# A change to a kernel

A Trainium2 kernel in raw Bass. Each change is traced through the code before it is run; then its result is given, and at the end why.

## The inputs

From the reference program:

~~~python
D_MODEL = 2048
BATCH = 1
SEQ = 256
DEPTH = 1
MEM_LEN = 256
HEAD_DIM = 128
D_MIX = D_MODEL
N_MOBA_HEADS = D_MIX // 2 // HEAD_DIM
MOBA_WIDTH = N_MOBA_HEADS * HEAD_DIM
N_MEM_HEADS = 4
MEM_WIDTH = N_MEM_HEADS * HEAD_DIM
POOL_WIDTH = D_MIX - MOBA_WIDTH - MEM_WIDTH
POOL_WINDOWS = (2, 4, 8, 16)
N_POOL_GROUPS = len(POOL_WINDOWS)
POOL_GROUP_DIM = POOL_WIDTH // N_POOL_GROUPS
MOBA_BLOCK = 256
MOBA_TOPK = 3
QUERY_CHUNK = 32
EPS = 1e-6
IN_SIZES = (MOBA_WIDTH, MOBA_WIDTH, MOBA_WIDTH, MOBA_WIDTH,
            POOL_WIDTH, POOL_WIDTH,
            MEM_WIDTH, MEM_WIDTH)
D_IN = sum(IN_SIZES)
IN_OFFSETS = [int(o) for o in np.cumsum(IN_SIZES)[:-1]]
kernel_name = "hybrid_moba_pool_memory_layer"
_drawn_inputs = setup_inputs
def setup_inputs(seed: int = 0) -> dict:
    key = jax.random.key(seed)
    ks = jax.random.split(key, 11)
    f32 = jnp.float32
    x = jax.random.normal(ks[0], (BATCH, SEQ, D_MODEL), f32)
    mem = jax.random.normal(ks[1], (BATCH, MEM_LEN, D_MODEL), f32)
    norm_g = 1.0 + 0.02 * jax.random.normal(ks[2], (DEPTH, D_MODEL), f32)
    mem_norm_g = 1.0 + 0.02 * jax.random.normal(ks[3], (DEPTH, D_MODEL), f32)
    w_in = jax.random.normal(ks[4], (DEPTH, D_MODEL, D_IN), f32) * D_MODEL ** -0.5
    w_mem_kv = jax.random.normal(ks[5], (DEPTH, D_MODEL, 2 * MEM_WIDTH), f32) * D_MODEL ** -0.5
    w_pool = jax.random.normal(ks[6], (DEPTH, N_POOL_GROUPS, POOL_GROUP_DIM, POOL_GROUP_DIM), f32) * POOL_GROUP_DIM ** -0.5
    pool_scale = 1.0 + 0.1 * jax.random.normal(ks[7], (DEPTH, POOL_WIDTH), f32)
    w_out = jax.random.normal(ks[8], (DEPTH, D_MIX, D_MODEL), f32) * D_MIX ** -0.5
    final_norm_g = 1.0 + 0.02 * jax.random.normal(ks[9], (D_MODEL,), f32)
    return {"x": x, "mem": mem, "norm_g": norm_g, "mem_norm_g": mem_norm_g,
            "w_in": w_in, "w_mem_kv": w_mem_kv, "w_pool": w_pool,
            "pool_scale": pool_scale, "w_out": w_out, "final_norm_g": final_norm_g}
def setup_inputs(seed=0):
    import zlib
    import numpy as np
    out = dict(_drawn_inputs(seed))
    spreads = {}
    factors = {'norm_g': 7.001, 'mem_norm_g': 8.0, 'final_norm_g': 2.789}
    for name, (base, spread) in spreads.items():
        noise = np.random.default_rng([zlib.crc32(name.encode()), seed]).standard_normal(out[name].shape)
        drawn = base * np.exp(spread * noise) if base else spread * noise
        out[name] = __import__('jax').numpy.asarray(drawn.astype(out[name].dtype))
    for name, factor in factors.items():
        out[name] = (out[name] * factor).astype(out[name].dtype)
    return out
~~~

## The kernel

This version passes the check below. Parts that the changes do not touch are left out, as marked.

~~~python
from contextlib import ExitStack
import concourse.bass as bass
from concourse import mybir
F32 = mybir.dt.float32
F32R = mybir.dt.float32r
ALU = mybir.AluOpType
ACT = mybir.ActivationFunctionType
AX = mybir.AxisListType
P = 128
D = 2048
S = 256
M = 256
HD = 128
KT = D // P
COLS = 512
NF = COLS // P
# ... lines 17 to 29 stand in the diff
GROUPS = OUT0 + D // COLS
LAST = GROUPS - 1
PIECES = GROUPS * PPG
TOKENS_ON_ROWS = (MV, V0, V1)
CAUSAL_JOBS = {V1: 0, GA0: 1}
MEM_JOB = GM
JOBS = (V1, GA0, GM)
# ... lines 37 to 39 left out
def build(nc, x, mem, norm_g, mem_norm_g, w_in, w_mem_kv, w_pool, pool_scale, w_out, final_g, out):
    with ExitStack() as ctx:
        def sb(name, shape, dt=F32, stack=ctx):
            return stack.enter_context(nc.sbuf_tensor(name, shape, dt))
        def sem(name):
            return ctx.enter_context(nc.semaphore(name))
        w_raw = sb("w_raw", [P, RAW, TPP, COLS])
        w_hi = sb("w_hi", [P, SPLIT, TPP, COLS], F32R)
        w_lo = sb("w_lo", [P, SPLIT, TPP, COLS], F32R)
        early = ExitStack()
        xT = sb("xT", [P, KT, 2, S], F32R, early)
        early.close()
        w_end = sb("w_end", [P, SPLIT, 2, TPP, COLS], F32R)
        early = ExitStack()
        mem_nat = sb("mem_nat", [P, TH, D], F32, early)
        x_nat = sb("x_nat", [P, TH, D], F32, early)
        early.close()
        yT = sb("yT", [P, KT, 2, S], F32R)
        early = ExitStack()
        memT = sb("memT", [P, KT, 2, S], F32R, early)
        early.close()
        early = ExitStack()
        qT = sb("qT", [P, 2 * NF, S], F32, early)
        kT = sb("kT", [P, 2 * NF, S], F32, early)
        early.close()
        x_res = sb("x_res", [P, TH, D])
        early = ExitStack()
        qmT = sb("qmT", [P, NF, S], F32, early)
        early.close()
        v = sb("v", [P, TH, 2 * COLS])
        fg = sb("fg", [P, D])
        mkT = sb("mkT", [P, NF, S])
        mv = sb("mv", [P, TH, COLS])
        early = ExitStack()
        probs = sb("probs", [P, NF, 2 * S], F32, early)
        probsT = sb("probsT", [P, NF, 2 * S], F32, early)
        early.close()
        early = ExitStack()
        u_pad = sb("u_pad", [P, NF, PAD + S], F32, early)
        sum_a = sb("sum_a", [P, NF, PAD + S], F32, early)
        sum_b = sb("sum_b", [P, NF, PAD + S], F32, early)
        early.close()
        early = ExitStack()
        squares = sb("squares", [P, D], F32, early)
        kept = ExitStack()
        diag = sb("diag", [P, TH, P], F32, kept)
        mem_rstd = sb("mem_rstd", [P, 1, M], F32, kept)
        kept.close()
        end_scaled = sb("end_scaled", [P, TH, COLS], F32, early)
        early.close()
        probs_end = sb("probs_end", [P, 2 * NF, 2 * S])
        att = sb("att", [P, 2, NF, S])
        part_b = sb("part_b", [P, NF, S])
        gate = sb("gate", [P, NF, S])
# ... lines 94 to 101 stand in the diff
        sums = sb("sums", [P, NF, 2])
        rsum = sb("rsum", [P, NF, 2])
# ... lines 104 to 119 stand in the diff
        hi_done = sem("hi_done")
        lo_done = sem("lo_done")
        piece_used = sem("piece_used")
# ... lines 123 to 128 stand in the diff
        ms_ready = sem("ms_ready")
        rstd_ready = sem("rstd_ready")
        table_loaded = sem("table_loaded")
        scaled = sem("scaled")
        diag_ready = sem("diag_ready")
        spread = sem("spread")
        spread_read = sem("spread_read")
# ... lines 136 to 138 left out
        turned_lo = sem("turned_lo")
# ... lines 140 to 154 left out
        y_ready = sem("y_ready")
        y_hi = sem("y_hi")
        y_lo = sem("y_lo")
        summed = sem("summed")
        sq_done = sem("sq_done")
        weighted = sem("weighted")
# ... lines 161 to 170 stand in the diff
        x_dram = x[0].rearrange("(h p) d -> h p d", p=P)
        out_dram = out[0].rearrange("(h p) d -> h p d", p=P)
        def bank0(g):
            return 4 * (g % 2)
        def halves_of(n):
            if LAST * PPG <= n < LAST * PPG + SPLIT:
                return w_end[:, n % SPLIT, 0], w_end[:, n % SPLIT, 1]
            return w_hi[:, n % SPLIT], w_lo[:, n % SPLIT]
        def pieces_to_split(n):
            ahead = n - (LAST * PPG - SPLIT)
            if ahead < 0:
                return range(n + SPLIT, n + SPLIT + 1)
            return range(min(n + SPLIT + ahead, PIECES), min(n + SPLIT + ahead + 2, PIECES))
        block = ctx.enter_context(nc.Block())
# ... lines 185 to 196 stand in the diff
                sp.dma_start(w_raw[:, a], kv_dram[1, a]).then_inc(landed[a], 16)
            with sp.Fori(0, OUT0 - Q0) as g:
                for a in range(PPG):
                    sp.wait_ge(lo_done, g * PPG + (PPG + a + 1))
                    sp.dma_start(w_raw[:, a], in_dram[bass.ds(g, 1), a].rearrange("g p t c -> p (g t) c")
                                 ).then_inc(landed[a], 16)
            with sp.Fori(0, GROUPS - OUT0) as g:
                for a in range(PPG):
                    sp.wait_ge(lo_done, g * PPG + ((OUT0 - 1) * PPG + a + 1))
                    sp.dma_start(w_raw[:, a], out_w_dram[bass.ds(g, 1), a].rearrange("g p t c -> p (g t) c")
                                 ).then_inc(landed[a], 16)
            for h in range(TH):
                for i in range(3):
                    c = slice(i * COLS, (i + 1) * COLS)
                    sp.wait_ge(finished_dve, 3 * h + i + 1)
                    sp.dma_start(out_dram[h, :, c], x_res[:, h, c]).then_inc(stored, 16)
                sp.wait_ge(finished_act, h + 1)
                sp.dma_start(out_dram[h, :, D - COLS:], end_scaled[:, h]).then_inc(stored, 16)
            sp.wait_ge(stored, 16 * 4 * TH)
        @block.gpsimd
        def _(pool):
            pool.memset(ones[:, :], 1.0).then_inc(ones_ready, 1)
            pool.memset(ident[:, :], 0.0).then_inc(pool_self, 1)
            pool.memset(mask[:, :], 0.0).then_inc(pool_self, 1)
            pool.memset(power[:, :], -0.5).then_inc(consts_ready, 1)
            pool.wait_ge(pool_self, 2)
            pool.affine_select(out=ident[:, :], in_=ident[:, :], compare_op=ALU.not_equal, fill=1.0, base=0,
# ... lines 224 to 229 left out
            for i, w in enumerate(WINDOWS):
                pool.memset(inv_cnt[:, i, w - 1:], 1.0 / w).then_inc(consts_ready, 1)
            for i in range(2):
                pool.wait_ge(ms_ready, i + 1)
                pool.tensor_tensor(rstd_in[:, i], ms_in[:, i], power[:, :], ALU.pow).then_inc(rstd_ready, 1)
            pool.wait_ge(evacuated, MK + 1)
            pool.wait_ge(spread_read, 1)
            pool.tensor_tensor(mkT[:, :, :], mkT[:, :, :], mem_rstd[:, :, :].to_broadcast([P, NF, M]),
                               ALU.mult).then_inc(mk_scaled, 1)
# ... lines 239 to 241 left out
            for i, g in enumerate(GATES):
                pool.wait_ge(gate_tanh, i + 1)
                pool.wait_ge(att_ready, 2 * (i + 1))
                pool.tensor_tensor(gate[:, :, :], gate[:, :, :], att[:, i % 2], ALU.mult).then_inc(gate_att, 1)
            pool.wait_ge(fg_landed, 16)
            for g in range(OUT0, LAST):
                c = (g - OUT0) * COLS
                pool.wait_ge(sq_done, TH * (g - OUT0 + 1))
                for h in range(TH):
                    pool.tensor_tensor(x_res[:, h, c:c + COLS], x_res[:, h, c:c + COLS], fg[:, c:c + COLS],
# ... lines 252 to 258 stand in the diff
                for kt in kts:
                    for h in range(TH):
                        c = kt % 2 * S + h * P
                        t = pe.transpose(ps[:, bank + kt // 2 % 4, c:c + P], nat[:, h, kt * P:(kt + 1) * P], ident[:, :])
                    if kt % 2:
                        t.then_inc(turned, 1)
            def rows_are_features(n, moving):
                hi, lo = halves_of(n)
# ... lines 267 to 272 stand in the diff
                                  stop=(kt == KT - 1), skip_group_check=True)
                        m = pe.matmul(acc[:, 0:S], lo[:, t, f * P:(f + 1) * P], moving[:, kt, 0],
                                      start=False, stop=(kt == KT - 1), skip_group_check=True)
                m.then_inc(piece_used, 1)
            def rows_are_tokens(n, stationary, halves=range(TH)):
                hi, lo = halves_of(n)
                g, a = divmod(n, PPG)
                for t in range(TPP):
                    kt = a * TPP + t
                    for h in halves:
                        acc = ps[:, bank0(g) + h, :]
                        tok = slice(h * P, (h + 1) * P)
                        pe.matmul(acc, stationary[:, kt, 0, tok], hi[:, t, :], start=(kt == 0), stop=False)
                        pe.matmul(acc, stationary[:, kt, 0, tok], lo[:, t, :], start=False, stop=False)
                        m = pe.matmul(acc, stationary[:, kt, 1, tok], hi[:, t, :], start=False, stop=(kt == KT - 1))
                return m
            def scores(g, pair):
                for f in range(2 * pair, 2 * pair + 2):
                    b = bank0(g + 1) + f
                    if g == MEM_JOB:
                        pe.wait_ge(mk_scaled, 1)
                        for h in range(TH):
                            m = pe.matmul(ps[:, b, h * M:(h + 1) * M], qmT[:, f, h * P:(h + 1) * P], mkT[:, f, :],
                                          start=True, stop=True)
                    else:
                        head = NF * CAUSAL_JOBS[g] + f
                        pe.matmul(ps[:, b, 0:P], qT[:, head, 0:P], kT[:, head, 0:P], start=True, stop=True)
                        m = pe.matmul(ps[:, b, P:P + S], qT[:, head, P:S], kT[:, head, :], start=True, stop=True)
                m.then_inc(scores_ready, 1)
            def turn_probs(g, pair):
                pe.wait_ge(probs_ready, 2 * JOBS.index(g) + pair + 1)
                for f in range(2 * pair, 2 * pair + 2):
                    b = bank0(g + 1) + f
                    if g == MEM_JOB:
                        for h in range(TH):
                            for k in range(TH):
                                m = pe.transpose(ps[:, b, k * S + h * P:k * S + (h + 1) * P],
                                                 probs_end[:, f, h * M + k * P:h * M + (k + 1) * P], ident[:, :])
                    else:
                        for c in range(3):
                            m = pe.transpose(ps[:, b, c * P:(c + 1) * P], probs[:, f, c * P:(c + 1) * P], ident[:, :])
                m.then_inc(probs_turned, 1)
            def weigh_values(g, pair):
                pe.wait_ge(probsT_ready, 2 * JOBS.index(g) + pair + 1)
                for f in range(2 * pair, 2 * pair + 2):
                    b = bank0(g + 1) + f
                    if g == MEM_JOB:
                        for k in range(TH):
                            m = pe.matmul(ps[:, b, 0:S], mv[:, k, f * HD:(f + 1) * HD],
                                          probs_end[:, NF + f, k * S:(k + 1) * S], start=(k == 0), stop=(k == 1))
                    else:
                        c = (NF * CAUSAL_JOBS[g] + f) * HD
                        pe.matmul(ps[:, b, 0:S], v[:, 0, c:c + HD], probsT[:, f, 0:S], start=True, stop=False)
                        m = pe.matmul(ps[:, b, P:S], v[:, 1, c:c + HD], probsT[:, f, S:S + P],
                                      start=False, stop=True)
                m.then_inc(pv_done, 1)
# ... lines 329 to 340 stand in the diff
                    pe.wait_ge(evacuated, g - 1)
                if a == 0 and g >= OUT0 + 2:
                    pe.wait_ge(summed, g - 1 - OUT0)
                if a == 0 and g - 1 in BRANCHES:
# ... lines 345 to 361 stand in the diff
                        m.then_inc(half_used, 1)
                elif g >= OUT0:
                    rows_are_tokens(n, yT).then_inc(piece_used, 1)
                elif g in TOKENS_ON_ROWS:
# ... lines 366 to 377 stand in the diff
                    m.then_inc(spread, 1)
# ... lines 379 to 387 stand in the diff
                        pe.wait_ge(evacuated, g)
                        scores(g, 0)
                        scores(g, 1)
                    if a == 4:
                        turn_probs(g, 0)
                    if a == 5:
                        turn_probs(g, 1)
                        weigh_values(g, 0)
                    if a == 6:
                        weigh_values(g, 1)
                if g == GP and a == 5:
                    pe.wait_ge(wp_landed, 16)
                    pe.wait_ge(pooled_ready, NF)
# ... lines 401 to 419 stand in the diff
                    act.wait_ge(squared, 2 * i + h)
                act.activation(squares[:, :], nat[:, h, :], ACT.Square,
# ... lines 422 to 431 stand in the diff
                act.wait_ge(max_ready, j + 1)
                for f in range(2 * pair, 2 * pair + 2):
                    for h in range(TH):
                        c, w = (h * M, M) if g == MEM_JOB else (h * P, P + h * P)
                        dst = probs_end if g == MEM_JOB else probs
                        m = act.activation(dst[:, f, c:c + w], ps[:, bank0(g + 1) + f, c:c + w], ACT.Exp,
                                           bias=nmax[:, f, h:h + 1], accum_out=sums[:, f, h:h + 1])
                m.then_inc(exp_done, 1)
            def copy_probsT(g, pair):
# ... lines 441 to 444 left out
                w = 2 * S if g == MEM_JOB else S + P
                b = bank0(g + 1) + 2 * pair
                dst = probs_end[:, NF + 2 * pair:NF + 2 * pair + 2] if g == MEM_JOB else probsT[:, 2 * pair:2 * pair + 2]
                act.activation(dst[:, :, 0:w], ps[:, b:b + 2, 0:w], ACT.Copy).then_inc(probsT_ready, 1)
            def copy_att(g, pair):
                j = JOBS.index(g)
                act.wait_ge(pv_done, 2 * j + pair + 1)
                if g == MEM_JOB:
                    act.wait_ge(y_ready, 2)
# ... lines 454 to 466 stand in the diff
                g, a = divmod(n, PPG)
                if a == PPG - 1 and g < OUT0 and g not in TOKENS_ON_ROWS:
                    act.wait_ge(piece_used, n + 1)
                    if g >= 1:
                        act.wait_ge(evacuated, g)
                    if g - 1 in GATES:
# ... lines 473 to 492 stand in the diff
                    if a == 0:
                        exps(g, 0)
                        exps(g, 1)
                    if a == 4:
                        copy_probsT(g, 0)
                    if a == 5:
# ... lines 499 to 502 left out
                if g == GA1 and a == 2:
                    act.wait_ge(scores_ready, 4)
                    for h in range(TH):
                        act.dma_start(x_res[:, h], x_dram[h]).then_inc(res_landed, 16)
                    act.dma_start(fg[:, :], final_g.rearrange("(a d) -> a d", a=1).partition_broadcast(P)
                                  ).then_inc(fg_landed, 16)
                if g == GP and a == 5:
                    act.wait_ge(mixed, 1)
# ... lines 511 to 517 stand in the diff
                    act.wait_ge(evacuated, g + 1)
                    act.activation(part_b[:, :, :], gate[:, :, :], ACT.Tanh).then_inc(gate_tanh, 1)
                if g - 1 in GATES:
                    i = GATES.index(g - 1)
                    if a == 1:
                        act.wait_ge(y_ready, i + 1)
                        act.activation(yT[:, NF * i:NF * (i + 1), 0], gate[:, :, :], ACT.Copy).then_inc(y_hi, 1)
                if OUT0 <= g < LAST and a == PPG - 1:
# ... lines 526 to 541 stand in the diff
            def settle(ins):
                steps[0] += 1
                ins.then_inc(dve_self, 1)
# ... lines 545 to 550 stand in the diff
                dve.wait_ge(squared, 2 * i + 2)
# ... lines 552 to 561 stand in the diff
                if g == MV:
                    for h in range(TH):
                        m = dve.tensor_scalar(mv[:, h], ps[:, bank0(g) + h, :], rstd_in[:, 0, h:h + 1], None, ALU.mult)
                    m.then_inc(evacuated, 1)
                    return
                if g in TOKENS_ON_ROWS:
                    dst = {V0: v[:, :, 0:COLS], V1: v[:, :, COLS:]}[g]
                    dve.tensor_copy(dst, ps[:, bank0(g):bank0(g) + TH, :]).then_inc(evacuated, 1)
                    return
                dst = {MK: mkT, QM: qmT, Q0: qT[:, 0:NF], Q1: qT[:, NF:], K0: kT[:, 0:NF], K1: kT[:, NF:],
# ... lines 572 to 575 left out
                hi_part = ps[:, bank0(g):bank0(g) + NF, 0:S]
                dve.scalar_tensor_tensor(out=dst[:, :, :], in0=hi_part, scalar=FACTOR.get(g, 1.0), in1=part_b[:, :, :],
                                         op0=ALU.mult, op1=ALU.add).then_inc(evacuated, 1)
            def mask_and_max(g, pair):
                j = 2 * JOBS.index(g) + pair
                dve.wait_ge(scores_ready, j + 1)
                b = bank0(g + 1) + 2 * pair
                own = slice(2 * pair, 2 * pair + 2)
                if g == MEM_JOB:
                    dve.tensor_reduce(nmax[:, own, :], ps[:, b:b + 2, :].rearrange("p f (h k) -> p f h k", h=TH),
                                      AX.X, ALU.max, negate=True).then_inc(max_ready, 1)
                    return
                diag = ps[:, b:b + 2, :].rearrange("p f (h k) -> p f h k", h=TH)[:, :, :, 0:P]
                settle(dve.tensor_tensor(diag, diag, mask[:, :].rearrange("p (f h k) -> p f h k", f=1, h=1)
                                         .to_broadcast([P, 2, TH, P]), ALU.add))
                dve.tensor_reduce(nmax[:, own, 0:1], ps[:, b:b + 2, 0:P], AX.X, ALU.max, negate=True)
                dve.tensor_reduce(nmax[:, own, 1:2], ps[:, b:b + 2, P:P + S], AX.X, ALU.max,
                                  negate=True).then_inc(max_ready, 1)
            def normalise(g, pair):
                j = 2 * JOBS.index(g) + pair
                dve.wait_ge(exp_done, j + 1)
                own = slice(2 * pair, 2 * pair + 2)
                settle(dve.reciprocal(rsum[:, own, :], sums[:, own, :]))
                for h in range(TH):
                    c, w = (h * M, M) if g == MEM_JOB else (h * P, P + h * P)
                    part = (probs_end if g == MEM_JOB else probs)[:, own, c:c + w]
                    m = dve.tensor_tensor(part, part, rsum[:, own, h:h + 1].to_broadcast([P, 2, w]), ALU.mult)
                m.then_inc(probs_ready, 1)
            def pool_windows():
                dve.wait_ge(evacuated, U + 1)
                dve.wait_ge(pads_zero, 3)
                dve.wait_ge(consts_ready, 3 + NF)
                src = u_pad
                for i in range(NF):
                    dst, sh = (sum_a, sum_b)[i % 2], 1 << i
                    settle(dve.tensor_tensor(dst[:, i:, PAD:], src[:, i:, PAD:], src[:, i:, PAD - sh:PAD - sh + S],
                                             ALU.add))
                    src = dst
                for i, w in enumerate(WINDOWS):
                    total = (sum_a, sum_b)[i % 2]
                    first = slice(PAD, PAD + WINDOWS[-1])
                    rest = slice(PAD + WINDOWS[-1], PAD + S)
                    settle(dve.tensor_tensor(total[:, i, first], total[:, i, first], inv_cnt[:, i, :], ALU.mult))
                    settle(dve.tensor_tensor(u_pad[:, i, first], total[:, i, first], u_pad[:, i, first], ALU.subtract))
                    dve.scalar_tensor_tensor(out=u_pad[:, i, rest], in0=total[:, i, rest], scalar=1.0 / w,
                                             in1=u_pad[:, i, rest], op0=ALU.mult, op1=ALU.subtract
# ... lines 622 to 629 stand in the diff
                g, a = divmod(n, PPG)
# ... lines 631 to 654 stand in the diff
                                          ALU.mult).then_inc(scaled, 1)
                if g == MV and a in (3, 5):
                    for b in range(2 * (a - 3), 2 * (a - 3) + 4):
                        turned_to_lo(xT, 1, b, 0)
                if g in JOBS:
                    if a == 0:
# ... lines 661 to 668 left out
                if g - 1 in GATES:
                    i = GATES.index(g - 1)
                    if a == 1:
                        dve.wait_ge(gate_att, i + 1)
                        dve.scalar_tensor_tensor(out=gate[:, :, :], in0=part_b[:, :, :], scalar=1.0, in1=gate[:, :, :],
                                                 op0=ALU.add, op1=ALU.mult).then_inc(y_ready, 1)
                    if a == 2:
                        dve.wait_ge(y_hi, i + 1)
                        own = slice(NF * i, NF * (i + 1))
                        dve.tensor_tensor(yT[:, own, 1], gate[:, :, :], yT[:, own, 0].bitcast(F32),
                                          ALU.subtract).then_inc(y_lo, 1)
                if OUT0 <= g < LAST and a == PPG - 1:
                    dve.wait_ge(piece_used, n + 1)
                    if g == OUT0:
                        dve.wait_ge(res_landed, 16 * TH)
                    c = (g - OUT0) * COLS
                    dve.tensor_tensor(x_res[:, :, c:c + COLS], ps[:, bank0(g):bank0(g) + TH, :],
# ... lines 686 to 706 stand in the diff
    import numpy as _np
    import concourse.bacc as _bacc
    from concourse import mybir as _mybir
    from concourse.bass_utils import run_bass_kernel_spmd as _run
    nc = _bacc.Bacc("TRN2", target_bir_lowering=False, num_devices=1)
    arrays, args = {}, []
# ... lines 713 to 716 left out
    args.append(nc.dram_tensor("out_0", (1, S, D), F32, kind="ExternalOutput").ap())
# ... lines 718 to 720 left out
~~~

## The check

Each version is built for the chip and then run in the instruction-level simulator with its race detector on. The run must end, and the outputs must be finite and agree with the reference within bounds. A version can fail by a data race, a semaphore race, a deadlock, NaN or inf, wrong values, a read of memory that it has not written, or a refusal by the build. The simulator fills memory that was never written with NaN and refuses most reads of bytes that still belong to an earlier tile.

## Change 1, to the kernel above

~~~diff
--- before.py
+++ after.py
@@ -17,13 +17,14 @@
 TH = S // P
 EPS = 1e-6
 SCALE = HD ** -0.5
+EC = COLS // 2
 WINDOWS = (2, 4, 8, 16)
 PAD = WINDOWS[-1] // 2
 MASKED = -3.0e38
 WARM_UP = 12
-MEM_BLOCKS = 4
 TPP = 2
 PPG = KT // TPP
+MC = TPP * P
 RAW = 8
 SPLIT = 4
 (MK, MV, Q0, Q1, K0, K1, V0, V1, GA0, GA1, U, GP, QM, GM, OUT0) = range(15)
@@ -94,8 +95,10 @@
         ident = sb("ident", [P, P])
         mask = sb("mask", [P, P])
         ones = sb("ones", [P, P])
-        rows = sb("rows", [2 * KT + NF, P])
-        cols = sb("cols", [P, 2 * KT + NF])
+        mem_rows = sb("mem_rows", [KT, P])
+        x_rows = sb("x_rows", [KT + NF, P])
+        mem_cols = sb("mem_cols", [P, KT])
+        x_cols = sb("x_cols", [P, KT + NF])
         wp = sb("wp", [P, NF, P])
         inv_cnt = sb("inv_cnt", [P, NF, WINDOWS[-1]])
         nmax = sb("nmax", [P, NF, 2])
@@ -104,16 +107,17 @@
         ssq_in = sb("ssq_in", [P, 2, TH])
         ms_in = sb("ms_in", [P, 2, TH])
         rstd_in = sb("rstd_in", [P, 2, TH])
-        ssq = sb("ssq", [P, TH, D // COLS])
+        ssq = sb("ssq", [P, TH, D // COLS + 1])
         sst = sb("sst", [P, TH])
-        ms = sb("ms", [P, TH])
         rstd = sb("rstd", [P, TH])
         power = sb("power", [P, 2])
         ps = ctx.enter_context(nc.psum_tensor("ps", [P, 8, 512], F32))
         landed = [sem(f"landed{i}") for i in range(RAW)]
-        rows_landed = sem("rows_landed")
+        first_landed = sem("first_landed")
+        mem_rows_landed = sem("mem_rows_landed")
+        x_rows_landed = sem("x_rows_landed")
         wp_landed = sem("wp_landed")
-        mem_landed = [sem(f"mem_landed{i}") for i in range(MEM_BLOCKS)]
+        mem_landed = [sem(f"mem_landed{i}") for i in range(PPG)]
         x_landed = [sem(f"x_landed{i}") for i in range(TH)]
         fg_landed = sem("fg_landed")
         res_landed = sem("res_landed")
@@ -123,6 +127,8 @@
         consts_ready = sem("consts_ready")
         ones_ready = sem("ones_ready")
         pool_self = sem("pool_self")
+        first_hi = sem("first_hi")
+        first_lo = sem("first_lo")
         rows_turned = sem("rows_turned")
         cols_ready = sem("cols_ready")
         squared = sem("squared")
@@ -161,10 +167,13 @@
         half_used = sem("half_used")
         ms2_ready = sem("ms2_ready")
         rstd2_ready = sem("rstd2_ready")
+        end_weighted = sem("end_weighted")
         finished_dve = sem("finished_dve")
         finished_act = sem("finished_act")
         stored = sem("stored")
         dve_self = sem("dve_self")
+        ENDS = ((0, slice(D - COLS, D), LAST - OUT0), (1, slice(D - COLS, D - EC), LAST - OUT0),
+                (1, slice(D - EC, D), LAST - OUT0 + 1))
         def pieces_of(w):
             return w.rearrange("(a t p) (g c) -> g a p t c", t=TPP, p=P, c=COLS)
         kv_dram, in_dram, out_w_dram = pieces_of(w_mem_kv[0]), pieces_of(w_in[0]), pieces_of(w_out[0])
@@ -185,12 +194,15 @@
         @block.sync
         def _(sp):
             for a in range(PPG):
-                if a < MEM_BLOCKS:
-                    c = slice(a * (D // MEM_BLOCKS), (a + 1) * (D // MEM_BLOCKS))
-                    sp.dma_start(mem_nat[:, :, c], mem[0, :, c].rearrange("(h p) d -> p h d", p=P)).then_inc(mem_landed[a], 16)
-                sp.dma_start(w_raw[:, a], kv_dram[0, a]).then_inc(landed[a], 16)
-                if a in (5, 6):
-                    sp.dma_start(x_nat[:, a - 5], x_dram[a - 5]).then_inc(x_landed[a - 5], 16)
+                c = slice(a * MC, (a + 1) * MC)
+                sp.dma_start(mem_nat[:, :, c], mem[0, :, c].rearrange("(h p) d -> p h d", p=P)).then_inc(mem_landed[a], 16)
+                if a == 0:
+                    sp.dma_start(w_raw[:, 0, 0], kv_dram[0, 0, :, 0]).then_inc(first_landed, 16)
+                    sp.dma_start(w_raw[:, 0, 1], kv_dram[0, 0, :, 1]).then_inc(landed[0], 16)
+                else:
+                    sp.dma_start(w_raw[:, a], kv_dram[0, a]).then_inc(landed[a], 16)
+            for h in range(TH):
+                sp.dma_start(x_nat[:, h], x_dram[h]).then_inc(x_landed[h], 16)
             sp.dma_start(wp[:, :, :], w_pool[0].rearrange("g c d -> c g d")).then_inc(wp_landed, 16)
             for a in range(PPG):
                 sp.wait_ge(lo_done, a + 1)
@@ -252,7 +264,10 @@
                                        ALU.mult).then_inc(weighted, 1)
             for h in range(TH):
                 pool.wait_ge(ms2_ready, h + 1)
-                pool.tensor_tensor(rstd[:, h:h + 1], ms[:, h:h + 1], power[:, 0:1], ALU.pow).then_inc(rstd2_ready, 1)
+                pool.wait_ge(sq_done, TH * (LAST - OUT0) + 2 * h + 1)
+                last = LAST - OUT0 + h
+                pool.tensor_scalar(rstd[:, h:h + 1], ssq[:, h, last:last + 1], sst[:, h:h + 1], -0.5, ALU.add, ALU.pow
+                                   ).then_inc(rstd2_ready, 1)
         @block.tensor
         def _(pe):
             def turn_input(nat, i, kts, bank):
@@ -267,6 +282,8 @@
                 g, a = divmod(n, PPG)
                 for t in range(TPP):
                     kt = a * TPP + t
+                    if n == 0 and t == 1:
+                        pe.wait_ge(lo_done, 1)
                     for f in range(NF):
                         acc = ps[:, bank0(g) + f, :]
                         pe.matmul(acc, hi[:, t, f * P:(f + 1) * P], moving[:, kt], start=(kt == 0),
@@ -329,12 +346,12 @@
             pe.wait_ge(ones_ready, 1)
             for i in range(WARM_UP):
                 pe.matmul(ps[:, 1, 0:P], ones[:, :], ones[:, :], start=True, stop=True)
-            pe.wait_ge(rows_landed, 48)
+            pe.wait_ge(mem_rows_landed, 16)
             pe.wait_ge(consts_ready, 3)
-            pe.transpose(ps[:, 0, 0:2 * KT + NF], rows[:, :], ident[0:2 * KT + NF, 0:2 * KT + NF]).then_inc(rows_turned, 1)
-            for b in range(MEM_BLOCKS // 2):
+            pe.transpose(ps[:, 0, 0:KT], mem_rows[:, :], ident[0:KT, 0:KT]).then_inc(rows_turned, 1)
+            for b in range(2):
                 pe.wait_ge(mem_landed[b], 16)
-                turn_input(mem_nat, 0, range(4 * b, 4 * b + 4), 4)
+                turn_input(mem_nat, 0, range(2 * b, 2 * b + 2), 4)
             for n in range(PIECES):
                 g, a = divmod(n, PPG)
                 if a == 0 and 2 <= g < OUT0 + 2:
@@ -345,17 +362,22 @@
                     pe.wait_ge(att_ready, 2 * (BRANCHES.index(g - 1) + 1))
                 if a == 0 and g == Q1:
                     pe.wait_ge(spread_read, 1)
+                    pe.wait_ge(cols_ready, 2)
                 if a == 0 and g == Q0:
                     pe.wait_ge(turned_lo, KT)
-                if g == MK:
+                if n == 0:
+                    pe.wait_ge(turned_lo, 1)
+                    pe.wait_ge(first_lo, 1)
+                if g == MK and a > 0:
                     pe.wait_ge(turned_lo, a + 1)
                 if g == MK and a == 0:
                     pe.wait_ge(cols_ready, 1)
                 if g == MV and a == 0:
-                    pe.wait_ge(turned_lo, KT // 2)
+                    pe.wait_ge(turned_lo, PPG)
                 if g >= OUT0 and a % 2 == 0:
                     pe.wait_ge(y_lo, min(a // 2 + 1, len(GATES)))
-                pe.wait_ge(lo_done, n + 1)
+                if n > 0:
+                    pe.wait_ge(lo_done, n + 1)
                 if g == LAST:
                     m = rows_are_tokens(n, yT, range(0, 1))
                     if a == PPG - 1:
@@ -366,12 +388,15 @@
                     rows_are_tokens(n, memT if g == MV else xT).then_inc(piece_used, 1)
                 else:
                     rows_are_features(n, memT if g == MK else xT)
-                if g == MK and a in (1, 2):
-                    pe.wait_ge(mem_landed[a + 1], 16)
-                    pe.wait_ge(turned_lo, 2 * a)
-                    turn_input(mem_nat, 0, range(4 * a + 4, 4 * a + 8), 4)
-                if g == MV and a == 1:
-                    pe.wait_ge(turned_lo, KT // 2)
+                if g == MK and a + 2 < PPG:
+                    pe.wait_ge(mem_landed[a + 2], 16)
+                    if a >= 2:
+                        pe.wait_ge(turned_lo, a - 1)
+                    turn_input(mem_nat, 0, range(2 * a + 4, 2 * a + 6), 4)
+                if g == MV and a == 2:
+                    pe.wait_ge(turned_lo, PPG)
+                    pe.wait_ge(x_rows_landed, 32)
+                    pe.transpose(ps[:, 7, M:M + KT + NF], x_rows[:, :], ident[0:KT + NF, 0:KT + NF]).then_inc(rows_turned, 1)
                     pe.wait_ge(diag_ready, 1)
                     for h in range(TH):
                         m = pe.matmul(ps[:, 7, h * P:(h + 1) * P], ones[:, :], diag[:, h], start=True, stop=True)
@@ -379,9 +404,9 @@
                 if g == MV and a in (3, 5):
                     if a == 3:
                         pe.wait_ge(evacuated, MK + 1)
-                        pe.wait_ge(scaled, 2)
+                        pe.wait_ge(scaled, TH)
                     else:
-                        pe.wait_ge(turned_lo, KT // 2 + 4)
+                        pe.wait_ge(turned_lo, PPG + 4)
                     turn_input(x_nat, 1, range(4 * (a - 3), 4 * (a - 3) + 8), 0)
                 if g in JOBS:
                     if a == 0:
@@ -401,19 +426,31 @@
                     for i in range(NF):
                         m = pe.matmul(ps[:, bank0(g + 1) + i, 0:S], wp[:, i, :], u_pad[:, i, PAD:], start=True, stop=True)
                     m.then_inc(mixed, 1)
-            for a in range(PPG):
-                m = rows_are_tokens(LAST * PPG + a, yT, range(1, 2))
-            m.then_inc(half_used, 1)
+            for e in range(2):
+                for kt in range(KT):
+                    hi, lo = halves_of(LAST * PPG + kt // TPP)
+                    acc = ps[:, bank0(LAST) + 1 + e, 0:EC]
+                    c = slice(e * EC, (e + 1) * EC)
+                    pe.matmul(acc, yT[:, kt, 0, P:S], hi[:, kt % TPP, c], start=(kt == 0), stop=False)
+                    pe.matmul(acc, yT[:, kt, 0, P:S], lo[:, kt % TPP, c], start=False, stop=False)
+                    m = pe.matmul(acc, yT[:, kt, 1, P:S], hi[:, kt % TPP, c], start=False, stop=(kt == KT - 1))
+                m.then_inc(half_used, 1)
         @block.scalar
         def _(act):
             def split_hi(n):
-                act.wait_ge(landed[n % RAW], 16 * (n // RAW + 1))
                 if SPLIT <= n < LAST * PPG:
                     act.wait_ge(piece_used, n - SPLIT + 1)
                 elif n == LAST * PPG:
                     act.wait_ge(piece_used, OUT0 * PPG)
                 elif n >= LAST * PPG + SPLIT:
                     act.wait_ge(piece_used, n - 2 * SPLIT + 1)
+                if n == 0:
+                    act.wait_ge(first_landed, 16)
+                    act.activation(w_hi[:, 0, 0], w_raw[:, 0, 0], ACT.Copy).then_inc(first_hi, 1)
+                    act.wait_ge(landed[0], 16)
+                    act.activation(w_hi[:, 0, 1], w_raw[:, 0, 1], ACT.Copy).then_inc(hi_done, 1)
+                    return
+                act.wait_ge(landed[n % RAW], 16 * (n // RAW + 1))
                 act.activation(halves_of(n)[0], w_raw[:, n % RAW], ACT.Copy).then_inc(hi_done, 1)
             def square_input(nat, i, h):
                 if 2 * i + h:
@@ -422,10 +459,10 @@
                                accum_out=ssq_in[:, i, h:h + 1]).then_inc(squared, 1)
             def turned_to_hi(dst, i, b, bank):
                 act.wait_ge(turned, KT // 2 * i + b + 1)
+                gains = x_cols if i else mem_cols
                 for kt in (2 * b, 2 * b + 1):
-                    gain = (KT if i == 0 else 0) + kt
                     m = act.activation(dst[:, kt, 0], ps[:, bank + b % 4, kt % 2 * S:(kt % 2 + 1) * S], ACT.Copy,
-                                       scale=cols[:, gain:gain + 1])
+                                       scale=gains[:, kt:kt + 1])
                 m.then_inc(turned_hi, 1)
             def exps(g, pair):
                 j = 2 * JOBS.index(g) + pair
@@ -454,13 +491,20 @@
                 b = bank0(g + 1) + 2 * pair
                 act.activation(att[:, min(j, 1), 2 * pair:2 * pair + 2], ps[:, b:b + 2, 0:S],
                                ACT.Copy).then_inc(att_ready, 1)
-            act.dma_start(rows[KT:2 * KT, :], mem_norm_g.rearrange("a (r c) -> (a r) c", c=P)).then_inc(rows_landed, 16)
-            act.dma_start(rows[0:KT, :], norm_g.rearrange("a (r c) -> (a r) c", c=P)).then_inc(rows_landed, 16)
-            act.dma_start(rows[2 * KT:, :], pool_scale.rearrange("a (r c) -> (a r) c", c=P)).then_inc(rows_landed, 16)
+            def square_sum(h, c, i):
+                if sq_count[0]:
+                    act.wait_ge(sq_done, sq_count[0])
+                act.activation(squares[:, 0:c.stop - c.start], x_res[:, h, c], ACT.Square, scale=D ** -0.5,
+                               accum_out=ssq[:, h, i:i + 1]).then_inc(sq_done, 1)
+                sq_count[0] += 1
+            sq_count = [0]
+            act.dma_start(mem_rows[:, :], mem_norm_g.rearrange("a (r c) -> (a r) c", c=P)).then_inc(mem_rows_landed, 16)
             act.wait_ge(ones_ready, 1)
             act.activation(nmax[:, 0, 0:1], ones[:, 0:1], ACT.Exp).then_inc(table_loaded, 1)
+            act.dma_start(x_rows[0:KT, :], norm_g.rearrange("a (r c) -> (a r) c", c=P)).then_inc(x_rows_landed, 16)
+            act.dma_start(x_rows[KT:, :], pool_scale.rearrange("a (r c) -> (a r) c", c=P)).then_inc(x_rows_landed, 16)
             act.wait_ge(cols_ready, 1)
-            for b in range(KT // 4):
+            for b in range(SPLIT):
                 turned_to_hi(memT, 0, b, 4)
                 split_hi(b)
             for n in range(PIECES):
@@ -473,20 +517,19 @@
                         act.wait_ge(y_ready, GATES.index(g - 1) + 1)
                     act.activation(part_b[:, :, :], ps[:, bank0(g):bank0(g) + NF, S:2 * S], ACT.Copy,
                                    scale=FACTOR.get(g, 1.0)).then_inc(part_b_ready, 1)
-                if g == MK and a in (1, 2):
-                    turned_to_hi(memT, 0, 2 * a + 2, 4)
-                    turned_to_hi(memT, 0, 2 * a + 3, 4)
+                if g == MK and a + SPLIT < PPG:
+                    turned_to_hi(memT, 0, a + SPLIT, 4)
                 for m in pieces_to_split(n):
                     split_hi(m)
-                if g == MK and a in (0, 3):
-                    if a == 0:
-                        for b in range(MEM_BLOCKS):
-                            act.wait_ge(mem_landed[b], 16)
-                    square_input(mem_nat, 0, a // 3)
                 if g == MK and a in (4, 5):
-                    act.wait_ge(x_landed[a - 4], 16)
-                    square_input(x_nat, 1, a - 4)
+                    for b in range(PPG):
+                        act.wait_ge(mem_landed[b], 16)
+                    square_input(mem_nat, 0, a - 4)
+                if g == MK and a in (6, 7):
+                    act.wait_ge(x_landed[a - 6], 16)
+                    square_input(x_nat, 1, a - 6)
                 if g == MV and a in (3, 5):
+                    act.wait_ge(cols_ready, 2)
                     for b in range(2 * (a - 3), 2 * (a - 3) + 4):
                         turned_to_hi(xT, 1, b, 0)
                 if g in JOBS:
@@ -511,7 +554,7 @@
                     act.wait_ge(y_ready, 1)
                     for i in range(NF):
                         m = act.activation(att[:, 0, i], ps[:, bank0(g + 1) + i, 0:S], ACT.Copy,
-                                           scale=cols[:, 2 * KT + i:2 * KT + i + 1])
+                                           scale=x_cols[:, KT + i:KT + i + 1])
                         if i % 2:
                             m.then_inc(att_ready, 1)
                 if g in GATES and a == PPG - 1:
@@ -526,16 +569,14 @@
                     c = (g - OUT0) * COLS
                     act.wait_ge(summed, g - OUT0 + 1)
                     for h in range(TH):
-                        act.wait_ge(sq_done, TH * (g - OUT0) + h) if g > OUT0 or h else None
-                        act.activation(squares[:, 0:COLS], x_res[:, h, c:c + COLS], ACT.Square,
-                                       accum_out=ssq[:, h, g - OUT0:g - OUT0 + 1]).then_inc(sq_done, 1)
-            for h in range(TH):
-                act.wait_ge(summed, LAST - OUT0 + h + 1)
-                act.wait_ge(sq_done, TH * (LAST - OUT0) + h)
-                act.activation(squares[:, 0:COLS], x_res[:, h, D - COLS:], ACT.Square,
-                               accum_out=ssq[:, h, LAST - OUT0:]).then_inc(sq_done, 1)
-                act.wait_ge(rstd2_ready, h + 1)
-                act.activation(end_scaled[:, h], end_scaled[:, h], ACT.Copy, scale=rstd[:, h:h + 1]).then_inc(finished_act, 1)
+                        square_sum(h, slice(c, c + COLS), g - OUT0)
+            for e, (h, c, i) in enumerate(ENDS):
+                act.wait_ge(summed, LAST - OUT0 + e + 1)
+                square_sum(h, c, i)
+                if e != 1:
+                    act.wait_ge(end_weighted, h + 1)
+                    act.wait_ge(rstd2_ready, h + 1)
+                    act.activation(end_scaled[:, h], end_scaled[:, h], ACT.Copy, scale=rstd[:, h:h + 1]).then_inc(finished_act, 1)
         @block.vector
         def _(dve):
             steps = [0]
@@ -545,6 +586,14 @@
                 dve.wait_ge(dve_self, steps[0])
             def split_lo(n):
                 hi, lo = halves_of(n)
+                if n == 0:
+                    dve.wait_ge(first_hi, 1)
+                    dve.tensor_tensor(w_lo[:, 0, 0], w_raw[:, 0, 0], w_hi[:, 0, 0].bitcast(F32), ALU.subtract
+                                      ).then_inc(first_lo, 1)
+                    dve.wait_ge(hi_done, 1)
+                    dve.tensor_tensor(w_lo[:, 0, 1], w_raw[:, 0, 1], w_hi[:, 0, 1].bitcast(F32), ALU.subtract
+                                      ).then_inc(lo_done, 1)
+                    return
                 dve.wait_ge(hi_done, n + 1)
                 dve.tensor_tensor(lo, w_raw[:, n % RAW], hi.bitcast(F32), ALU.subtract).then_inc(lo_done, 1)
             def mean_square(i):
@@ -552,10 +601,10 @@
                 dve.tensor_scalar(ms_in[:, i], ssq_in[:, i], 1.0 / D, EPS, ALU.mult, ALU.add).then_inc(ms_ready, 1)
             def turned_to_lo(dst, i, b, bank):
                 dve.wait_ge(turned_hi, KT // 2 * i + b + 1)
+                gains = x_cols if i else mem_cols
                 for kt in (2 * b, 2 * b + 1):
-                    gain = (KT if i == 0 else 0) + kt
                     m = dve.scalar_tensor_tensor(out=dst[:, kt, 1], in0=ps[:, bank + b % 4, kt % 2 * S:(kt % 2 + 1) * S],
-                                                 scalar=cols[:, gain:gain + 1], in1=dst[:, kt, 0].bitcast(F32),
+                                                 scalar=gains[:, kt:kt + 1], in1=dst[:, kt, 0].bitcast(F32),
                                                  op0=ALU.mult, op1=ALU.subtract)
                 m.then_inc(turned_lo, 1)
             def evacuate(g):
@@ -622,8 +671,8 @@
                                              ).then_inc(pooled_ready, 1)
             dve.wait_ge(table_loaded, 1)
             dve.wait_ge(rows_turned, 1)
-            dve.tensor_copy(cols[:, :], ps[:, 0, 0:2 * KT + NF]).then_inc(cols_ready, 1)
-            for b in range(KT // 4):
+            dve.tensor_copy(mem_cols[:, :], ps[:, 0, 0:KT]).then_inc(cols_ready, 1)
+            for b in range(SPLIT):
                 turned_to_lo(memT, 0, b, 4)
                 split_lo(b)
             for n in range(PIECES):
@@ -631,24 +680,25 @@
                 if a == PPG - 1 and g < OUT0:
                     dve.wait_ge(piece_used, n + 1)
                     evacuate(g)
-                if g == MK and a in (1, 2):
-                    turned_to_lo(memT, 0, 2 * a + 2, 4)
-                    turned_to_lo(memT, 0, 2 * a + 3, 4)
+                if g == MK and a + SPLIT < PPG:
+                    turned_to_lo(memT, 0, a + SPLIT, 4)
                 for m in pieces_to_split(n):
                     split_lo(m)
-                if g == MK and a == 4:
+                if g == MK and a == 6:
                     mean_square(0)
-                if g == MK and a == 5:
+                if g == MK and a == 7:
                     dve.wait_ge(rstd_ready, 1)
                     for h in range(TH):
                         m = dve.tensor_scalar(diag[:, h], ident[:, :], rstd_in[:, 0, h:h + 1], None, ALU.mult)
                     m.then_inc(diag_ready, 1)
-                if g == MK and a == 6:
+                if g == MV and a == 0:
                     mean_square(1)
-                if g == MV and a == 1:
+                if g == MV and a == 2:
+                    dve.wait_ge(rows_turned, 2)
+                    dve.tensor_copy(x_cols[:, :], ps[:, 7, M:M + KT + NF]).then_inc(cols_ready, 1)
                     dve.wait_ge(spread, 1)
                     dve.tensor_copy(mem_rstd[:, 0, :], ps[:, 7, 0:M]).then_inc(spread_read, 1)
-                if g == MV and a == 0:
+                if g == MV and a == 1:
                     dve.wait_ge(rstd_ready, 2)
                     for h in range(TH):
                         dve.tensor_scalar(x_nat[:, h, :], x_nat[:, h, :], rstd_in[:, 1, h:h + 1], None,
@@ -686,21 +736,27 @@
                                       x_res[:, :, c:c + COLS], ALU.add).then_inc(summed, 1)
             dve.wait_ge(sq_done, TH * (LAST - OUT0))
             settle(dve.tensor_reduce(sst[:, :], ssq[:, :, 0:LAST - OUT0], AX.X, ALU.add))
-            settle(dve.tensor_scalar(sst[:, :], sst[:, :], 1.0 / D, EPS, ALU.mult, ALU.add))
-            for h in range(TH):
-                dve.wait_ge(half_used, h + 1)
-                dve.tensor_tensor(x_res[:, h, D - COLS:], ps[:, bank0(LAST) + h, :], x_res[:, h, D - COLS:],
+            dve.tensor_scalar(sst[:, :], sst[:, :], EPS, None, ALU.add).then_inc(ms2_ready, 1)
+            for e, (h, c, i) in enumerate(ENDS):
+                dve.wait_ge(half_used, e + 1)
+                dve.tensor_tensor(x_res[:, h, c], ps[:, bank0(LAST) + e, 0:c.stop - c.start], x_res[:, h, c],
                                   ALU.add).then_inc(summed, 1)
-                dve.wait_ge(summed, LAST - OUT0 + h + 1)
-                dve.wait_ge(fg_landed, 16)
-                dve.tensor_tensor(end_scaled[:, h], x_res[:, h, D - COLS:], fg[:, D - COLS:], ALU.mult)
-                dve.wait_ge(sq_done, TH * (LAST - OUT0) + h + 1)
-                dve.tensor_scalar(ms[:, h:h + 1], ssq[:, h, LAST - OUT0:], 1.0 / D, sst[:, h:h + 1], ALU.mult,
-                                  ALU.add).then_inc(ms2_ready, 1)
+                dve.wait_ge(summed, LAST - OUT0 + e + 1)
+                if e == 0:
+                    dve.wait_ge(fg_landed, 16)
+                weigh = dve.tensor_tensor(end_scaled[:, h, c.start - (D - COLS):c.stop - (D - COLS)], x_res[:, h, c],
+                                          fg[:, c], ALU.mult)
+                if e == 1:
+                    dve.wait_ge(sq_done, TH * (LAST - OUT0) + 2)
+                    dve.wait_ge(ms2_ready, 1)
+                    dve.tensor_tensor(sst[:, 1:2], sst[:, 1:2], ssq[:, 1, i:i + 1], ALU.add
+                                      ).then_inc(ms2_ready, 1)
+                    continue
+                weigh.then_inc(end_weighted, 1)
                 dve.wait_ge(rstd2_ready, h + 1)
                 dve.wait_ge(weighted, TH * (LAST - OUT0))
-                for c in range(0, D - COLS, COLS):
-                    dve.tensor_scalar(x_res[:, h, c:c + COLS], x_res[:, h, c:c + COLS], rstd[:, h:h + 1], None,
+                for b in range(0, D - COLS, COLS):
+                    dve.tensor_scalar(x_res[:, h, b:b + COLS], x_res[:, h, b:b + COLS], rstd[:, h:h + 1], None,
                                       ALU.mult).then_inc(finished_dve, 1)
 _INS = ["x", "mem", "norm_g", "mem_norm_g", "w_in", "w_mem_kv", "w_pool", "pool_scale", "w_out", "final_norm_g"]
 def kernel(**inputs):
~~~

### Trace

1. Hunks in order.
- Constants: EC=256 and MC=256; MEM_BLOCKS removed.
- `rows`/`cols` split into `mem_rows`, `x_rows`, `mem_cols`, `x_cols`. `ssq` gets 5 columns; `ms` is gone.
- New semaphores: `first_landed`, `mem_rows_landed`, `x_rows_landed`, `first_hi`, `first_lo`, `end_weighted`; also `ENDS`.
- SP: `mem` loads in 8 blocks, piece 0 in two halves, x after them.
- Pool: final power reads `ssq` and `sst`.
- PE: half-piece wait, `mem_rows` turned into bank 0, one `mem` block turned per piece, `x_rows` turned into bank 7, last half in banks 5 and 6.
- ACT and DVE: matching splits, gains, squares and tail.

2. Space. The 32+16+16+32+32+32 KiB arenas, 8 KiB for mkT/mv, 16 KiB for probs_end and 16 KiB for att/part_b/gate make 204800 bytes. The constant squares take 1536, both row tensors 1024, columns 144, wp 2048, inv_cnt 256, and nmax/sums/rsum 96. The input statistics take 48; ssq 40, sst 8, rstd 8 and power 8 make 64. Total: 210016. The Trainium skill's SBUF page gives about 208 KiB usable, 212992 bytes. It fits.

3. Piece 0. ACT waits `first_landed` 16, writes w_hi[0,0], then waits `landed[0]` 16 and writes w_hi[0,1] with `hi_done`. DVE writes w_lo[0,0] after `first_hi`, and w_lo[0,1] after `hi_done` 1. PE starts after `turned_lo` 1 and `first_lo` 1, and waits `lo_done` 1 at t=1. Both kt 0 and 1 belong to mem block 0. SP reloads slot 0 only after `lo_done` 1, which also follows the first half on DVE. `landed[0]` reaches 32 for piece 8, as `16 * (n // RAW + 1)` expects.

4. Can the memory turns stall or overwrite a bank? Blocks 0 and 1 go to banks 4 and 5 before the loop. After piece 0, block 2 goes to bank 6; after piece 1, block 3 goes to bank 7. After piece 2, block 4 takes bank 4 behind `turned_lo` 1, and after piece 5 block 7 takes bank 7 behind `turned_lo` 4. ACT's prologue needs `turned` 3 after `split_hi(0)` and `split_hi(1)`, so piece 0 can run. At n=0 it needs `turned` 5, after piece 2, whose split 2 came in the prologue. At n=3 it needs block 7, after piece 5, split at n=1. No cycle here, and every reused bank has its wait.

5. Statistics. ACT squares mem at n=4 and 5, x at n=6 and 7. DVE makes mean 0 at n=6 (`squared` 2), diag at n=7 (`rstd_ready` 1), mean 1 at n=8 (`squared` 4), and scales x_nat at n=9 (`rstd_ready` 2). PE turns x after piece 11 with `scaled` 2. diag lies after the 8 KiB `squares`, so they are disjoint. These orders hold.

6. Gains at MV a=2 (n=10). PE waits `turned_lo` 8 and `x_rows_landed` 32, then writes ps[:,7,256:276] by `pe.transpose(ps[:, 7, M:M + KT + NF], ...).then_inc(rows_turned, 1)`. Shapes are legal: 20 rows against a 20×20 identity. Its next lines are `pe.wait_ge(diag_ready, 1)` and two matmuls into ps[:,7,0:128] and ps[:,7,128:256]. MV itself accumulates in banks 4 and 5, so bank 7 holds no open sum.

7. What does DVE do meanwhile? It runs `dve.wait_ge(rows_turned, 2)` and `dve.tensor_copy(x_cols[:, :], ps[:, 7, M:M + KT + NF])`, and only afterwards `dve.wait_ge(spread, 1)`. Is that copy ordered against the two matmuls? It follows the transpose, but nothing makes the matmuls wait for it. The sole gate between them, `diag_ready`, was raised by DVE at n=7, before this copy in DVE's order, so it is already met. `cols_ready` 2 is awaited by PE only at Q1. Nor does the copy wait for the matmuls, since `spread` is awaited after it.

8. Do disjoint columns save it? The bytes differ: columns 256 to 275 against 0 to 255. Yet all four quadrants of bank 7 are read by DVE and written by PE. The skill's PSUM page says a VectorE read and a TensorE write in the same bank and quadrant collide even at disjoint columns, raise an error, and can return wrong data. The semaphore order must be by bank and quadrant. This is an unordered pair, likely adjacent in time because PE has nothing else to await after the transpose. In the old code, the turn into bank 0 was followed by turns into banks 4 and up, and MK waited `cols_ready` 1.

9. Other new gain uses. ACT waits `cols_ready` 2 before x gains; DVE's use follows its own copy and then `turned_hi` from ACT. At GP `x_cols[:, KT + i]` holds pool_scale, loaded to rows 16 to 19. x banks 0 to 3 wait `evacuated` 1, and their second round waits `turned_lo` 12. These hold.

10. Tail on PE. Group 17 has bank base 4: token half 0 in bank 4, then e=0 and e=1 in banks 5 and 6, 256 columns each. `half_used` reaches 1, 2, 3. DVE reads bank 4+e after `half_used` e+1, always a different bank from PE's next sum. Weights 136 to 139 stay in w_end and 140 to 143 in w_hi, with their `lo_done` waits met in the loop.

11. Tail statistics. Three groups leave `sq_done` at 6 and `summed` at 3; ENDS adds 7,8,9 and 4,5,6. Pool h=0 waits `ms2_ready` 1 and `sq_done` 7 and reads ssq[:,0,3]. DVE adds ssq[:,1,3] after `sq_done` 8, raising `ms2_ready` to 2; pool h=1 waits 9 and reads ssq[:,1,4]. Squares scaled by D**-0.5 sum to the mean, and EPS is added once. `tensor_scalar` on Pool takes one [P,1] pointer and one immediate, all in SBUF; the skill does not say whether pow is allowed in that form, though Pool already runs pow in `tensor_tensor`.

12. ACT's final scale awaits `end_weighted` h+1. For h=1 that increment comes with the second half's product, behind the first half's on DVE, with waits between. For row 0 Pool's power gates both scalers. No tail deadlock appears.

13. Weighing. The values and counts otherwise agree. The fault met first is in bank 7 at MV a=2: the DVE copy into `x_cols` and the spread matmuls have no order in either direction. What remains open is whether the detector treats disjoint columns in one bank as a conflict; the forecast is that it reports the bank conflict.

Verdict before the run: it fails with a data race (chance of passing: 32 in 100).

### Result

The version was refused by the build.

~~~text
AssertionError: tensor_scalar on nc.gpsimd: op0=add and op1=pow must each be one of bypass, add, subtract, mult, max, min, is_equal, is_gt, is_ge, is_le, is_lt, the Pool engine's TENSOR_SCALAR op set (neuron-cc: NCC_IXCG966 "Instruction engine check failed (Pool)"; a bit-vector op pair is a Vector-engine-only form there, NCC_IBIR766). not_equal and the bit-vector ops run on nc.vector.tensor_scalar; divide, pow, mod and abs_max on neither engine's tensor_scalar
  line 774, in kernel: build(nc, *args)
  line 228, in build: @block.gpsimd
  line 269, in _: pool.tensor_scalar(rstd[:, h:h + 1], ssq[:, h, last:last + 1], sst[:, h:h + 1], -0.5, ALU.add, ALU.pow
~~~

## Trying a fix

The build refuses the Pool `tensor_scalar` that writes `rstd[:, h:h + 1]`, because its op1 is `ALU.pow`. The message lists the ops that form may take on Pool; `add` is among them, `pow` is on neither engine's `tensor_scalar`. Change 1 set this off by fusing the sum of `ssq` and `sst` with the power, where the old line ran `pow` in `tensor_tensor`. Step 11 left the form open. The repair must supply `(ssq + sst) ** -0.5` in allowed forms. Pool can add by `tensor_tensor` into `rstd`, wait for that write, then raise it to `power[:, 0:1]`, which holds -0.5. That keeps the sum on Pool. A new semaphore counts the adds, since left-out lines may raise `pool_self` further. The other printed `pow`, on `rstd_in`, already uses `tensor_tensor`.

~~~diff
--- before.py
+++ after.py
@@ -167,4 +167,5 @@
         half_used = sem("half_used")
         ms2_ready = sem("ms2_ready")
+        ms2_summed = sem("ms2_summed")
         rstd2_ready = sem("rstd2_ready")
         end_weighted = sem("end_weighted")
@@ -267,6 +268,8 @@
                 pool.wait_ge(sq_done, TH * (LAST - OUT0) + 2 * h + 1)
                 last = LAST - OUT0 + h
-                pool.tensor_scalar(rstd[:, h:h + 1], ssq[:, h, last:last + 1], sst[:, h:h + 1], -0.5, ALU.add, ALU.pow
-                                   ).then_inc(rstd2_ready, 1)
+                pool.tensor_tensor(rstd[:, h:h + 1], ssq[:, h, last:last + 1], sst[:, h:h + 1],
+                                   ALU.add).then_inc(ms2_summed, 1)
+                pool.wait_ge(ms2_summed, h + 1)
+                pool.tensor_tensor(rstd[:, h:h + 1], rstd[:, h:h + 1], power[:, 0:1], ALU.pow).then_inc(rstd2_ready, 1)
         @block.tensor
         def _(pe):
~~~

Both Pool instructions now use `tensor_tensor`, whose `pow` the passing version built. The new count is 1 for row 0 and 2 for row 1, and `rstd2_ready` still rises only after the power, so readers never see the bare sum. No SBUF is added. The weight against passing is the bank 7 overlap of steps 7 and 8, which this patch leaves: the run may now reach it and report the copy into `x_cols` against the spread matmuls. Chance of passing: 50 in 100.

The patched version failed with a data race.

~~~text
PsumBankConflict: PSUM bank conflict (core 0): DVE READ(ps) and the earlier PE WRITE(ps) both use PSUM bank 7, partitions 0-31, and nothing orders them: the earlier instruction is PE instruction #212 and engine DVE is only synchronized with PE instructions through #210. Two engines may not access one 2048-byte PSUM bank within the same 32-partition quadrant at the same time, reads included and whether or not their bytes overlap (here partitions 0-127 on PE and 0-127 on DVE): the bank is one single-ported RAM per partition and the hardware does not arbitrate. On trn2 the NEFF runs to completion and NRT reports TRAINIUM_NC_ERROR_TYPE_PSUM_COLLISION (NRT_EXEC_COMPLETED_WITH_ERR, code 1004), a colliding read can return corrupted data and a colliding Activation or DVE write is mostly dropped; measured for every pairing of a PE write, an Activation read or write and a DVE read or write in one block, clean across quadrants and across banks. Order the two with a semaphore wait, or put them on different banks. (neuron-cc's scheduler fences such pairs, in a pass concourse does not run; Tile se
~~~

### A second try, on top of the first

The run shows that the refused `pow` is gone and a fault it hid now shows, the one steps 7 and 8 found. On bank 7, DVE's READ of `ps`, likely `ps[:, 7, M:M + KT + NF]` into `x_cols`, is synchronized with PE only through #210, likely the `x_rows` transpose. PE #212 is then the second spread matmul. Disjoint columns do not help, and `diag_ready` is already raised. The message is cut after its remark on the scheduler. If both stay in bank 7, the repair must order all of PE's bank 7 writes against both DVE reads. Moving `dve.wait_ge(spread, 1)` before the first copy does so, and PE need not wait in between. Afterwards PE returns to bank 7 only from Q1, behind `spread_read` 1 and `cols_ready` 2.

~~~diff
--- before.py
+++ after.py
@@ -699,6 +699,6 @@
                 if g == MV and a == 2:
                     dve.wait_ge(rows_turned, 2)
+                    dve.wait_ge(spread, 1)
                     dve.tensor_copy(x_cols[:, :], ps[:, 7, M:M + KT + NF]).then_inc(cols_ready, 1)
-                    dve.wait_ge(spread, 1)
                     dve.tensor_copy(mem_rstd[:, 0, :], ps[:, 7, 0:M]).then_inc(spread_read, 1)
                 if g == MV and a == 1:
~~~

Both copies now follow the transpose and both matmuls. The spread needs only `diag_ready`, raised by DVE at n=7, so the earlier wait closes no cycle. The matmuls write columns 0 to 255, and their `start=True` clears bits, not data, so columns 256 to 275 keep the gains. No count or space changes. The remaining risk is a further fault later, in the x turns or the tail, which this stop may have hidden; the trace found none there. Chance of passing: 72 in 100.

The patched version passed the check.

The run confirms both patches together: Pool's add and `pow` build, and the reordered bank 7 reads pass; it was not run on a chip. The second patch cures the conflict. It gives up filling `x_cols` before the spread, so `cols_ready` 2 now comes after both matmuls, and the wait for `rows_turned` 2 is redundant. That left-out lines may raise `pool_self` was a guess; the new semaphore avoids resting on it.

## Why change 1 failed

The rule comes from the build message: on Pool, each op of a `tensor_scalar` must be on a fixed list that has `add` but not `pow`. The earlier kernel was protected by using another form, `tensor_tensor` with a `power` tensor of -0.5, for every power that is printed.

The second fault falls under the rule of the Trainium skill's PSUM page: two engines must be ordered by bank and quadrant, not by byte.

On a chip. The build refuses this version, so no program exists and nothing reaches a chip.

The trace in hindsight. Step 11 reached the right line and asked whether pow is allowed in that form, and then let it go: "though Pool already runs pow in `tensor_tensor`". It took legality in one instruction form as support for another. The printed code offered a warning: the old kernel kept a `power` tensor of -0.5 just to take powers through `tensor_tensor`, and the input statistics still do. An unconfirmed new op and form is a build risk, met before any schedule, yet step 13 never weighed it.

Steps 6 to 8 hold, and so does step 13's forecast of what the detector would report: once the build was repaired, it reported the pair in bank 7. Step 13 erred in calling that the fault met first. The patched version passes with that pair ordered, and the recounted space total, 210016 bytes, and the tail counts hold.

To carry over. When a change moves an ALU op into a different instruction form, as here `pow` from Pool `tensor_tensor` to Pool `tensor_scalar`, check that op against that engine and form. If it stays unconfirmed, rank the build refusal ahead of any race, and keep the race as the fault likely to show next.
